# A change to a kernel

A Trainium2 kernel in Tile. Each change is traced through the code before it is run; then its result is given, and at the end why.

## The inputs

From the reference program:

~~~python
D_MODEL = 1024
BATCH = 1
SEQ = 512
DEPTH = 2
N_MIXERS = 4
RMS_EPS = 1e-6
LN_EPS = 1e-5
SSD_EXPAND = 2
SSD_D_INNER = SSD_EXPAND * D_MODEL
SSD_HEAD_DIM = 64
SSD_N_HEADS = SSD_D_INNER // SSD_HEAD_DIM
SSD_N_GROUPS = 8
SSD_HEADS_PER_GROUP = SSD_N_HEADS // SSD_N_GROUPS
SSD_D_STATE = 128
SSD_CONV = 4
SSD_CHUNK = 128
SSD_BC_DIM = SSD_N_GROUPS * SSD_D_STATE
SSD_CONV_DIM = SSD_D_INNER + 2 * SSD_BC_DIM
SSD_IN_DIM = SSD_D_INNER + SSD_CONV_DIM + SSD_N_HEADS
CONF_WIDTH = D_MODEL
CONF_KERNEL = 31
LRU_WIDTH = 1280
LRU_BLOCK = 256
LRU_N_BLOCKS = LRU_WIDTH // LRU_BLOCK
LRU_CONV = 4
LRU_C = 8.0
SGU_CHUNK = 128
SGU_FFN = 4 * D_MODEL
SGU_HALF = SGU_FFN // 2
SGU_GROUPS = 8
SGU_GROUP_DIM = SGU_HALF // SGU_GROUPS
FFN_HIDDEN = 2816
FFN_CONV = 3
_first_inputs = first_inputs
_narrow_inputs = first_inputs
DEPTH_2 = 1
MEM_LEN = 256
MLA_HEADS = 8
QK_NOPE = 64
QK_ROPE = 32
V_HEAD = 64
Q_LORA = 256
KV_LORA = 256
ROPE_THETA = 10000.0
Q_BLOCK = 128
S5_GROUP_CH = 16
def setup_inputs(seed=0):
    out = dict(first_inputs(seed))
    for name, value in second_inputs(seed + 1).items():
        if name != "x":
            out[name + "_2"] = value
    return out
def setup_inputs(seed=0):
    import zlib
    import numpy as np
    out = dict(_drawn_inputs(seed))
    spreads = {}
    factors = {}
    for name, (base, spread) in spreads.items():
        noise = np.random.default_rng([zlib.crc32(name.encode()), seed]).standard_normal(out[name].shape)
        drawn = base * np.exp(spread * noise) if base else spread * noise
        out[name] = __import__('jax').numpy.asarray(drawn.astype(out[name].dtype))
    for name, factor in factors.items():
        out[name] = (out[name] * factor).astype(out[name].dtype)
    return out
~~~

## The kernel

This version passes the check below. Parts that the changes do not touch are left out, as marked.

~~~python
from contextlib import ExitStack
import numpy as np
import concourse.bass as bass
import concourse.tile as tile
from concourse import mybir
from concourse._compat import with_exitstack
from concourse.masks import make_identity
F32 = mybir.dt.float32
F32R = mybir.dt.float32r
BF16 = mybir.dt.bfloat16
I32 = mybir.dt.int32
AF = mybir.ActivationFunctionType
ALU = mybir.AluOpType
AX = mybir.AxisListType
PSUM = bass.MemoryType.PSUM
DRAM = bass.MemoryType.DRAM
P = 128
S = 512
NT = S // P
D = 1024
KD = D // P
UNIT = 2048
RMS_EPS = 1e-6
LN_EPS = 1e-5
ALPHA = 2.0 ** 0.25
@with_exitstack
def tile_model(ctx: ExitStack, tc: tile.TileContext, a: dict, out: bass.AP, stop=None, start=None):
    nc = tc.nc
    V, A, G, T = nc.vector, nc.scalar, nc.gpsimd, nc.tensor
    const = ctx.enter_context(tc.tile_pool(name="const", bufs=1))
    misc = ctx.enter_context(tc.tile_pool(name="misc", bufs=2))
    pacc = ctx.enter_context(tc.tile_pool(name="pacc", bufs=4, space=PSUM))
    paux = ctx.enter_context(tc.tile_pool(name="paux", bufs=4, space=PSUM))
    dram = ctx.enter_context(tc.tile_pool(name="dram", bufs=1, space=DRAM))
    dense = ctx.enter_context(ExitStack())
    wp = dense.enter_context(tc.tile_pool(name="wp", bufs=3))
    xpool = dense.enter_context(tc.tile_pool(name="xpool", bufs=1))
    stream = dict(raw=(wp, 2), part=(wp, 2))
    def aux(shape, dt=F32):
        return paux.tile(shape, dt, name="aux", tag="aux")
    def bank():
        return pacc.tile([P, S], F32, name="ps", tag="acc")
    def copy(o, i):
        A.activation(out=o, in_=i, func=AF.Copy)
    ident = const.tile([P, P], F32, name="ident")
    make_identity(nc, ident)
    ones1 = const.tile([P, P], F32, name="ones1")
    V.memset(ones1, 1.0)
    ones_d = const.tile([P, P], F32, name="ones_d")
    V.memset(ones_d, 1.0 / D)
    cols = const.tile([P, 8], F32, name="cols")
# ... lines 52 to 54 left out
    vec_at, vec_list = {}, []
    def vec(name, ap):
        vec_at[name] = sum(x.shape[0] for x in vec_list)
        vec_list.append(ap)
    def rows(ap):
        return ap.rearrange("(r p) -> r p", p=P)
    for n in ("norm_mix", "norm_ffn"):
# ... lines 62 to 77 left out
    vtab = const.tile([P, n_blk * P], F32, name="vtab")
    def load_vectors():
        with tc.tile_pool(name="vload", bufs=3) as vp:
# ... lines 81 to 89 left out
            for b in range(n_blk):
                blk = vp.tile([P, P], F32, name="vb", tag="vb")
# ... lines 92 to 98 left out
    def vcol(name, j=0):
        c = vec_at[name] + j
        return vtab[:, c:c + 1]
    def wunit(pieces, n):
        (rp, nr), (pp, npt) = stream["raw"], stream["part"]
        raw = rp.tile([P, UNIT], F32, name="raw", tag="raw", bufs=nr)
        for f, ap in pieces:
            nc.sync.dma_start(out=f(raw), in_=ap)
        hi = pp.tile([P, UNIT], F32R, name="hi", tag="hi", bufs=npt)
        lo = pp.tile([P, UNIT], F32R, name="lo", tag="lo", bufs=npt)
        copy(hi[:, :n], raw[:, :n])
        V.tensor_sub(lo[:, :n], raw[:, :n], hi[:, :n].bitcast(F32))
        return hi, lo
    def wcols(w, k0, kt, *spans):
        n = sum(s for _, s in spans)
        pieces, at = [], 0
        for c0, s in spans:
            src = w[k0:k0 + kt * P, c0:c0 + s].rearrange("(k p) c -> p k c", p=P)
            pieces.append((lambda t, at=at, s=s: t[:, :kt * n].rearrange("p (k c) -> p k c", k=kt)[:, :, at:at + s], src))
            at += s
        return [x[:, :kt * n].rearrange("p (k c) -> p k c", k=kt) for x in wunit(pieces, kt * n)]
    def mm3(ps, ah, al, bh, bl, start, stop):
        T.matmul(ps, lhsT=ah, rhs=bh, start=start, stop=False)
        T.matmul(ps, lhsT=ah, rhs=bl, start=False, stop=False)
        T.matmul(ps, lhsT=al, rhs=bh, start=False, stop=stop)
    def lin_t(w, kt, spans, bh, bl, n=S):
        hi, lo = wcols(w, 0, kt, *spans)
        res = []
        for m in range(0, sum(s for _, s in spans), P):
            ps = bank()
            mt = min(P, hi.shape[2] - m)
            for k in range(kt):
                mm3(ps[:mt, :n], hi[:, k, m:m + mt], lo[:, k, m:m + mt], bh[:, k, :], bl[:, k, :],
                    k == 0, k == kt - 1)
            res.append(ps)
        return res
    def split(xh, xl, x):
        copy(xh, x)
        V.tensor_sub(xl, x, xh.bitcast(F32))
    def rstd_cols(tiles, inv, eps=None):
        pn = aux([P, NT])
        for t in range(NT):
            for i, x in enumerate(tiles):
                T.matmul(pn[:, t:t + 1], lhsT=x[:, t * P:(t + 1) * P], rhs=inv, start=i == 0,
                         stop=i == len(tiles) - 1)
        r = misc.tile([P, NT], F32, name="rn", tag="rn", bufs=4)
        A.activation(out=r, in_=pn, func=AF.Sqrt, bias=rms_eps if eps is None else eps)
        V.reciprocal(r, r)
        return r
    def over_rows(r):
        dg = misc.tile([P, NT, P], F32, name="dg", tag="dg", bufs=1)
        V.tensor_mul(dg, ident[:, None, :].to_broadcast([P, NT, P]), r[:, :, None].to_broadcast([P, NT, P]))
        pb = aux([P, S])
        T.matmul(pb, lhsT=ones1, rhs=dg.rearrange("p a b -> p (a b)"), start=True, stop=True)
        rb = misc.tile([P, S], F32, name="rb", tag="rb", bufs=2)
        copy(rb, pb)
        return rb
    class Squares:
        def __init__(self):
            self.n = 0
            self.acc = misc.tile([P, S], F32, name="acc", tag="acc", bufs=2)
        def add(self, x):
            if self.n == 0:
                A.activation(out=self.acc, in_=x, func=AF.Square)
            else:
                sq = misc.tile([P, S], F32, name="sq", tag="sq", bufs=2)
                A.activation(out=sq, in_=x, func=AF.Square)
                V.tensor_add(self.acc, self.acc, sq)
            self.n += 1
    def scaled_split(xh, xl, x, g):
        A.activation(out=xh, in_=x, func=AF.Copy, scale=g)
        V.scalar_tensor_tensor(xl, in0=x, scalar=g, in1=xh.bitcast(F32), op0=ALU.mult, op1=ALU.subtract)
    xh = xpool.tile([P, KD, S], F32R, name="xh")
    xl = xpool.tile([P, KD, S], F32R, name="xl")
    def first_block(hp):
        h = hp.tile([P, KD, S], F32, name="h")
        class Rms:
            def __init__(self, g):
                self.g, self.sq = g, Squares()
            def add(self, k):
                self.sq.add(h[:, k, :])
                scaled_split(xh[:, k, :], xl[:, k, :], h[:, k, :], vcol(self.g, k))
            def finish(self):
                return rstd_cols([self.sq.acc], inv_d)
        def conv_ffn(i, rs, after):
# ... lines 184 to 186 left out
            with tc.tile_pool(name="mid", bufs=1) as mp, tc.tile_pool(name="ffn", bufs=2) as fp:
                mh = mp.tile([P, 12, S], F32R, name="mh")
                ml = mp.tile([P, 12, S], F32R, name="ml")
                def conv(ps, j):
                    u = fp.tile([P, S], F32, name="u", tag="u", bufs=3)
                    V.tensor_mul(u, ps, rs)
                    y = fp.tile([P, S], F32, name="y", tag="y", bufs=4)
                    A.activation(out=y, in_=u, func=AF.Identity, bias=vcol(cb, j), scale=vcol(cw, 2 * 44 + j))
                    for d in (1, 2):
                        V.scalar_tensor_tensor(y[:, d:], in0=u[:, :S - d], scalar=vcol(cw, (2 - d) * 44 + j),
                                               in1=y[:, d:], op0=ALU.mult, op1=ALU.add)
                    return y
                for half, (m0, m1) in enumerate(((0, 12), (12, 22))):
                    nk = m1 - m0
                    for m in range(m0, m1, 2):
                        gate = []
                        for q, ps in enumerate(lin_t(up, KD, [(m * P, 2 * P)], xh, xl)):
                            y = conv(ps, m + q)
                            g = fp.tile([P, S], F32, name="g", tag="g", bufs=3)
# ... lines 206 to 225 left out
        def ssd(rs, after):
            w = a["a_in_proj"][0]
            NG, NH = 8, 32
            y_d = dram.tile([16, P, S], F32, name="y_d")
            with ExitStack():
                with tc.tile_pool(name="ssdc", bufs=1) as cp, tc.tile_pool(name="ssd", bufs=2) as sp:
                    tri = cp.tile([P, P], F32, name="tri")
                    G.affine_select(out=tri, in_=ones1, pattern=[[1, P]], compare_op=ALU.is_ge, fill=0.0,
                                    base=0, channel_multiplier=-1)
                    dsk2 = cp.tile([P, NH], F32, name="dsk2")
                    nc.sync.dma_start(out=dsk2, in_=a["a_d_skip"][0].partition_broadcast(P))
                    dsk = cp.tile([P, 16], F32, name="dsk")
                    V.tensor_copy(dsk[0:64], dsk2[0:64, 0::2])
                    V.tensor_copy(dsk[64:128], dsk2[64:128, 1::2])
                    hv = cp.tile([NH, 2], F32, name="hv")
# ... lines 241 to 243 left out
                    acsn = cp.tile([P, NT, NH], F32, name="acsn")
                    dtn = cp.tile([P, NT, NH], F32, name="dtn")
                    den = cp.tile([P, NT, NH], F32, name="den")
                    acs_d = dram.tile([NH, S], F32, name="acs_d")
                    with tc.tile_pool(name="ssdt", bufs=1) as tp:
# ... lines 249 to 252 left out
                        def t32(n):
                            return tp.tile([NH, S], F32, name=n)
# ... lines 255 to 285 left out
                    def conv(ps, j, name):
                        u = sp.tile([P, S], F32, name="u", tag="u", bufs=2)
                        V.tensor_mul(u, ps, rs)
                        o = sp.tile([P, S], F32, name=name, tag=name)
                        A.activation(out=o, in_=u, func=AF.Identity, bias=vcol("a_conv_b", j),
                                     scale=vcol("a_conv_w", 3 * 32 + j))
                        for d in (1, 2, 3):
                            V.scalar_tensor_tensor(o[:, d:], in0=u[:, :S - d],
                                                   scalar=vcol("a_conv_w", (3 - d) * 32 + j),
                                                   in1=o[:, d:], op0=ALU.mult, op1=ALU.add)
                        A.activation(out=o, in_=o, func=AF.Silu)
                        return o
                    def ch(x, c):
                        return x[:, c * P:(c + 1) * P]
                    for g in range(NG):
# ... lines 301 to 307 left out
                        for q in range(2):
                            z = sp.tile([P, S], F32, name=f"sz{q}", tag=f"sz{q}", bufs=1)
# ... lines 310 to 312 left out
                        rowb = sp.tile([P, 4, S], F32, name="rowb", tag="rowb", bufs=2)
                        nc.sync.dma_start(out=rowb, in_=acs_d[4 * g:4 * g + 4, :].partition_broadcast(P))
                        ebc = sp.tile([P, 4, S], F32, name="ebc", tag="ebc", bufs=1)
                        A.activation(out=ebc, in_=rowb, func=AF.Exp)
                        ela = sp.tile([P, 4, NT], F32, name="ela", tag="ela", bufs=2)
# ... lines 318 to 327 left out
                        cbm = sp.tile([P, NT, P], F32, name="cbm", tag="cbm", bufs=1)
# ... lines 329 to 331 left out
                        xdt = sp.tile([P, NT, 4, 64], F32, name="xdt", tag="xdt", bufs=1)
                        xw = sp.tile([P, NT - 1, 4, 64], F32, name="xw", tag="xw", bufs=1)
                        bn = sp.tile([P, NT - 1, P], F32, name="bn", tag="bn", bufs=1)
# ... lines 335 to 339 left out
                            def by_head(x):
                                return x[:, c, 4 * g:4 * g + 4][:, :, None].to_broadcast([P, 4, 64])
# ... lines 342 to 347 left out
                        for c in range(NT - 1):
# ... lines 349 to 351 left out
                            s = sp.tile([P, 4, 64], F32, name=f"st{c}", tag=f"st{c}", bufs=1)
# ... lines 353 to 374 left out
                with tc.tile_pool(name="ymid", bufs=1) as mp:
                    yh = mp.tile([P, 8, S], F32R, name="yh")
                    yl = mp.tile([P, 8, S], F32R, name="yl")
                    op = mp.tile([P, KD, S], F32, name="op")
                    wo = a["a_out_proj"][0]
                    for half, (bh, bl) in enumerate(((xh, xl), (yh, yl))):
                        for k in range(8):
                            yk = mp.tile([P, S], F32, name="yk", tag="yk", bufs=4)
# ... lines 383 to 399 left out
        def conformer(rs, after):
            with tc.tile_pool(name="conf", bufs=1) as cp:
                cc = cp.tile([P, KD, S], F32, name="cc")
                conformer_conv(rs, cc)
                conformer_out(cc, after)
        def conformer_conv(rs, cc):
            with tc.tile_pool(name="cft", bufs=2) as fp:
                gg = fp.tile([P, KD, 30 + S], F32, name="gg", bufs=1)
# ... lines 408 to 410 left out
                for m in range(0, KD, 2):
                    va = lin_t(w, KD, [(m * P, 2 * P)], xh, xl)
                    ua = []
                    for q in range(2):
                        u = fp.tile([P, S], F32, name="ua", tag="ua", bufs=3)
# ... lines 416 to 418 left out
                    for q in range(2):
                        j = m + q
                        u = fp.tile([P, S], F32, name="ug", tag="ug", bufs=2)
# ... lines 422 to 425 left out
                    for q in range(2):
                        j = m + q
                        gh = fp.tile([P, 30 + S], F32R, name="gh", tag="gh", bufs=1)
                        gl = fp.tile([P, 30 + S], F32R, name="gl", tag="gl", bufs=1)
                        split(gh, gl, gg[:, j, :])
                        pc = aux([P, S])
                        for i in range(npe):
                            k = 2 * i
                            wc = vcol("b_dw_w", k * KD + j)
                            dh = fp.tile([P, P], F32R, name="dh", tag="dh", bufs=2)
                            dl = fp.tile([P, P], F32R, name="dl", tag="dl", bufs=2)
# ... lines 437 to 445 left out
        def conformer_out(cc, after):
            with tc.tile_pool(name="cout", bufs=1) as cp:
                yh = cp.tile([P, KD, S], F32R, name="ch")
                yl = cp.tile([P, KD, S], F32R, name="cl")
# ... lines 450 to 467 left out
        with tc.tile_pool(name="xload", bufs=4) as lp:
            xs = []
            for t in range(NT):
                xt = lp.tile([P, D], F32, name="xt", tag="xt")
# ... lines 472 to 479 left out
        def dump():
            for k in range(KD):
                pt = aux([P, NT, P])
                o = misc.tile([P, NT, P], F32, name="dump", tag="dump", bufs=2)
                for t in range(NT):
                    T.transpose(pt[:, t, :], h[:, k, t * P:(t + 1) * P], ident)
                V.tensor_copy(o, pt)
                nc.sync.dma_start(out=out[0].rearrange("(t p) c -> p t c", p=P)[:, :, k * P:(k + 1) * P], in_=o)
        def begin(g):
            r = Rms(g)
            for k in range(KD):
                r.add(k)
            return r
# ... lines 493 to 522 left out
    def bcast_row(pool, ap, n, name, **kw):
        t = pool.tile([P, n], F32, name=name, **kw)
        nc.sync.dma_start(out=t, in_=ap.partition_broadcast(P))
        return t
    def layer_norm(x, g, b, sp, n=D):
        nb = n // S
        st = sp.tile([P, nb, 6], F32, name="lnst", tag="lnst", bufs=2)
        for i in range(nb):
            V.bn_stats(st[:, i, :], x[:, i * S:(i + 1) * S])
        mv = sp.tile([P, 2], F32, name="lnmv", tag="lnmv", bufs=2)
        V.bn_aggr(mv, st.rearrange("p a b -> p (a b)"))
        r = sp.tile([P, 1], F32, name="lnr", tag="lnr", bufs=2)
        A.activation(out=r, in_=mv[:, 1:2], func=AF.Sqrt, bias=ln_eps)
# ... lines 536 to 540 left out
    def turn_split(bh, bl, src, nt, k):
        pt = aux([P, nt, P])
        for t in range(nt):
            T.transpose(pt[:, t, :], src(t)[:, k * P:(k + 1) * P], ident)
        split(bh, bl, pt.rearrange("p a b -> p (a b)"))
    def sin_cos(sp, ang, cosv, sinv, shape, tag):
        k = sp.tile(shape, F32, name=tag + "k", tag=tag + "k", bufs=1)
# ... lines 548 to 553 left out
        V.tensor_scalar(k, k, magic, None, op0=ALU.add)
        V.tensor_scalar(k, k, magic, None, op0=ALU.subtract)
# ... lines 556 to 559 left out
        A.activation(out=sinv, in_=ang, func=AF.Sin)
        V.scalar_tensor_tensor(k, in0=ang, scalar=-1.0, in1=ang, op0=ALU.mult, op1=ALU.max)
        V.tensor_scalar(k, k, -1.0, float(np.pi / 2), op0=ALU.mult, op1=ALU.add)
        A.activation(out=cosv, in_=k, func=AF.Sin)
    def final_norm(h, r, x_d):
        rs = over_rows(r)
        with tc.tile_pool(name="xop", bufs=2) as sp:
# ... lines 567 to 569 left out
            for t in range(NT):
                xo = sp.tile([P, D], F32, name="xo", tag="xo")
# ... lines 572 to 578 left out
    def hybrid(rs, g_d):
        w_in = a["w_in_2"][0]
        q_d = dram.tile([8, 96, S], F32, name="q_d")
        k_d = dram.tile([8, 96, S], F32, name="k_d")
        with ExitStack() as st:
            s5 = st.enter_context(tc.tile_pool(name="s5", bufs=1))
            ut = s5.tile([P, 4, S], F32, name="ut")
            vn = s5.tile([P, NT, 8, 64], F32, name="vn")
            cmask = s5.tile([P, P], F32, name="cmask")
# ... lines 588 to 595 left out
            with tc.tile_pool(name="gate", bufs=2) as gp, tc.tile_pool(name="attw", bufs=2) as sp:
                at0 = sp.tile([P, 4, S], F32, name="at0", bufs=1)
                for m in range(0, 16, 2):
                    for q, ps in enumerate(lin_t(w_in, KD, [(1056 + m * P, 2 * P)], xh, xl)):
                        gt = gp.tile([P, S], F32, name="gt", tag="gt")
# ... lines 601 to 616 left out
    def mla_project(rs, w_in, q_d, k_d, vn):
        with tc.tile_pool(name="mlap", bufs=2) as sp:
# ... lines 619 to 623 left out
            krt = sp.tile([32, S], F32, name="krt", tag="krt", bufs=1)
            V.tensor_mul(krt, ps[:32], rs[:32])
            posi = sp.tile([P, NT], I32, name="posi", tag="posi", bufs=1)
            nc.sync.dma_start(out=posi, in_=a["positions_2"][0].rearrange("(t p) -> p t", p=P))
            pos = sp.tile([P, NT], F32, name="pos", tag="pos", bufs=1)
            V.tensor_copy(pos, posi)
            fr = sp.tile([P, 16], F32, name="fr", tag="fr", bufs=1)
# ... lines 631 to 633 left out
            ang = sp.tile([P, NT, 16], F32, name="ang", tag="ang", bufs=1)
            V.tensor_mul(ang, pos[:, :, None].to_broadcast([P, NT, 16]), fr[:, None, :].to_broadcast([P, NT, 16]))
            cosn = sp.tile([P, NT, 16], F32, name="cosn", bufs=1)
            sinn = sp.tile([P, NT, 16], F32, name="sinn", bufs=1)
            sin_cos(sp, ang, cosn, sinn, [P, NT, 16], "rope")
            def rope(x, c, s, shape):
                x1, x2 = x[..., 0:16], x[..., 16:32]
                tt = [sp.tile(shape, F32, name=f"rt{i}", tag=f"rt{i}", bufs=1) for i in range(4)]
                for t, u, v in zip(tt, (x1, x2, x2, x1), (c, s, c, s)):
                    V.tensor_mul(t, u, v)
                V.tensor_sub(x1, tt[0], tt[1])
                V.tensor_add(x2, tt[2], tt[3])
            krn = sp.tile([P, NT, 32], F32, name="krn", bufs=1)
# ... lines 647 to 651 left out
            for nm, c0, gn in (("q", 0, "q_norm_g_2"), ("kv", 256, "kv_norm_g_2")):
                fs = []
                for q, ps in enumerate(lin_t(w_in, KD, [(c0, 256)], xh, xl)):
                    f = sp.tile([P, S], F32, name="lat", tag="lat", bufs=2)
                    V.tensor_mul(f, ps, rs)
                    fs.append(f)
                lh = sp.tile([P, 2, S], F32R, name="lh", tag="lh", bufs=1)
                ll = sp.tile([P, 2, S], F32R, name="ll", tag="ll", bufs=1)
# ... lines 660 to 669 left out
                for t in range(NT):
                    tk = slice(t * P, (t + 1) * P)
                    xt = sp.tile([P, 8, 96], F32, name="qk", tag="qk", bufs=2)
# ... lines 673 to 688 left out
                    for h4 in (0, 4):
# ... lines 690 to 692 left out
                        xo = sp.tile([96, 4, P], F32, name="qko", tag="qko", bufs=2)
# ... lines 694 to 696 left out
    def attend(sp, hd, po, q_d, k_d, vn, cmask):
        sc = 96 ** -0.5
        qt = sp.tile([96, S], F32, name="qt", tag="qt")
        kt = sp.tile([96, S], F32, name="kt", tag="kt")
        nc.sync.dma_start(out=qt, in_=q_d[hd])
        nc.sync.dma_start(out=kt, in_=k_d[hd])
        for i in range(NT):
# ... lines 704 to 707 left out
            mx = sp.tile([P, 4], F32, name="mx", tag="mx", bufs=4)
            V.reduce_max(mx[:, 0:1], ps[:, :n], axis=AX.X)
            V.tensor_scalar(mx[:, 1:2], mx[:, 0:1], -sc, None, op0=ALU.mult)
            pr = sp.tile([P, S], F32, name="pr", tag="pr")
# ... lines 712 to 717 left out
            pp = sp.tile([P, S], F32, name="pp", tag="pp")
# ... lines 719 to 723 left out
    def s5_tables(s5):
        stt = s5.tile([P, 5, 16], F32, name="stt")
        bb = s5.tile([P, 2, 16, 16], F32, name="bb")
        rot = s5.tile([P, 2, 16, P], F32, name="rot")
        pw = s5.tile([P, 2, 16], F32, name="pw")
        par = s5.tile([P, 2], F32, name="par")
        cn = s5.tile([P, 4, 2, 64], F32, name="cn")
        onesf = ones1
        zt = [s5.tile([P, 2, P], F32, name=f"zt{i}") for i in range(2)]
        et = s5.tile([P, 4, 2, P], F32, name="et")
        cc = s5.tile([P, 2, P], F32, name="cc5")
# ... lines 735 to 737 left out
        with tc.tile_pool(name="s5t", bufs=1) as tp:
            def r16(name, src=None):
                t = tp.tile([16, P], F32, name=name)
                if src is not None:
                    nc.sync.dma_start(out=t, in_=src)
                return t
            are = r16("are", a["s5_a_re_2"][0].rearrange("(q g) p -> q (g p)", g=2))
            aim = r16("aim", a["s5_a_im_2"][0].rearrange("(q g) p -> q (g p)", g=2))
            ldt = tp.tile([16, 2], F32, name="ldt")
# ... lines 747 to 774 left out
            braw = tp.tile([P, 2, 16, 16], F32, name="braw")
            for i, nm in enumerate(("s5_b_re_2", "s5_b_im_2")):
                nc.sync.dma_start(out=braw[:, i], in_=a[nm][0].rearrange("(q g) p h -> (g p) q h", g=2))
            tb = tp.tile([P, 16, 16], F32, name="tb")
# ... lines 779 to 785 left out
            pid = tp.tile([P, 2], I32, name="pid")
# ... lines 787 to 793 left out
            pn = tp.tile([P, 4, 16], F32, name="pn")
# ... lines 795 to 797 left out
            rt_ = tp.tile([P, 2, 16, 64], F32, name="rtmp")
# ... lines 799 to 817 left out
    def s5_scan(sp, s5, ut, q):
# ... lines 819 to 830 left out
        py = s5["py"]
# ... lines 832 to 838 left out
        pt = aux([P, 2, P])
        for i in range(2):
            T.transpose(pt[:, i, :], z[:, i, :], ident)
        btt = sp.tile([P, 2, P], F32, name="btt", tag="btt")
# ... lines 843 to 848 left out
        v0, v1, w0, w1, ta = (sp.tile([P, NT, P], F32, name=x, tag=x, bufs=1) for x in ("s5a", "s5b", "s5c", "s5d", "s5e"))
# ... lines 850 to 855 left out
        mg = sp.tile([P, P], F32, name="mg", tag="mg")
        V.tensor_scalar(mg, s5["onesf"], s5["mag"][:, q:q + 1], None, op0=ALU.mult)
        ini = [0.0, 0.0]
        for c in range(NT):
            for w_, v_, i0 in ((w0, v0, ini[0]), (w1, v1, ini[1])):
                V.tensor_tensor_scan(w_[:, c, :], mg, v_[:, c, :], i0, op0=ALU.mult, op1=ALU.add)
            if c < NT - 1:
                i4 = sp.tile([P, 4], F32, name="i4", tag="i4", bufs=4)
# ... lines 864 to 883 left out
    def merge(xn, x_d, g_d):
        ath, atl, sh, sl = xh[:, 0:4, :], xl[:, 0:4, :], xh[:, 4:8, :], xl[:, 4:8, :]
        with tc.tile_pool(name="mrg", bufs=1) as mp:
            mh = mp.tile([P, KD, S], F32R, name="mgh")
            ml = mp.tile([P, KD, S], F32R, name="mgl")
            for m in range(0, KD, 2):
                ya = lin_t(a["w_mla_o_2"][0], 4, [(m * P, 2 * P)], ath, atl)
                ym = []
                for q in range(2):
                    g1 = mp.tile([P, S], F32, name="g1", tag="g1", bufs=2)
                    nc.sync.dma_start(out=g1, in_=g_d[m + q])
                    y = mp.tile([P, S], F32, name="ym", tag="ym", bufs=3)
# ... lines 896 to 902 left out
                for q in range(2):
                    g2 = mp.tile([P, S], F32, name="g2", tag="g2", bufs=2)
                    nc.sync.dma_start(out=g2, in_=g_d[8 + m + q])
                    u = mp.tile([P, S], F32, name="sgu", tag="sgu", bufs=2)
# ... lines 907 to 922 left out
    def lin_n(w, kt, bh, bl, done):
        for n0 in range(0, D, S):
            pss = [bank() for _ in range(NT)]
            for k0 in range(0, kt, 4):
                hi, lo = wcols(w, k0 * P, 4, (n0, S))
                for t in range(NT):
                    tk = slice(t * P, (t + 1) * P)
                    for k in range(4):
                        mm3(pss[t], bh[:, k0 + k, tk], bl[:, k0 + k, tk], hi[:, k, :], lo[:, k, :], k0 + k == 0,
                            k0 + k == kt - 1)
            for t in range(NT):
                done(t, n0, pss[t])
    def dump_t(u, k):
        pt = aux([P, NT, P])
        o = misc.tile([P, NT, P], F32, name="dump", tag="dump", bufs=1)
        for t in range(NT):
            T.transpose(pt[:, t, :], u[:, t * P:(t + 1) * P], ident)
        V.tensor_copy(o, pt)
        nc.sync.dma_start(out=out[0].rearrange("(t p) c -> p t c", p=P)[:, :, k * P:(k + 1) * P], in_=o)
    def dump_n(x):
        for t in range(NT):
            nc.sync.dma_start(out=out[0, t * P:(t + 1) * P, :], in_=x[:, t, :])
    def cross_attention(xn):
        M = 2
        with ExitStack() as st:
            cp = st.enter_context(tc.tile_pool(name="xat", bufs=1))
            sp = st.enter_context(tc.tile_pool(name="xaw", bufs=2))
            mem = cp.tile([P, M, D], F32, name="mem")
            mth = cp.tile([P, KD, M * P], F32R, name="mth")
            mtl = cp.tile([P, KD, M * P], F32R, name="mtl")
# ... lines 953 to 955 left out
            for k in range(KD):
# ... lines 957 to 959 left out
                mt = sp.tile([P, M * P], F32, name="mt", tag="mt")
# ... lines 961 to 963 left out
            kt = cp.tile([P, 4, M * P], F32, name="xkt")
            vn = cp.tile([P, M, S], F32, name="xvn")
# ... lines 966 to 978 left out
            qt = cp.tile([P, 4, S], F32, name="xqt")
# ... lines 980 to 982 left out
            oh = cp.tile([P, 4, S], F32R, name="xoh")
            ol = cp.tile([P, 4, S], F32R, name="xol")
            sc = P ** -0.5
            for hd in range(4):
                pp = sp.tile([P, M, S], F32, name="xpp", tag="xpp")
                for t2 in range(0, NT, 2):
# ... lines 989 to 992 left out
                    mx = sp.tile([P, 4, 2], F32, name="xmx", tag="xmx", bufs=3)
                    V.reduce_max(mx[:, 0, :], ps, axis=AX.X)
                    V.tensor_scalar(mx[:, 1, :], mx[:, 0, :], -sc, None, op0=ALU.mult)
                    pr = sp.tile([P, 2, M * P], F32, name="xpr", tag="xpr")
# ... lines 997 to 1012 left out
    NE, CAP = 64, 104
    N_OVER = -(-S // CAP) - 1
    def moe(xn):
        NR = 1 + S + P
        xr_d = dram.tile([NR, D], F32, name="xr_d")
        acc_d = dram.tile([NR, D], F32, name="acc_d")
        with ExitStack() as st:
            cp = st.enter_context(tc.tile_pool(name="moec", bufs=1, side="right"))
            stream["raw"] = (st.enter_context(tc.tile_pool(name="moer", bufs=1, side="right")), 4)
            with tc.tile_pool(name="route", bufs=1) as rp:
                zero = rp.tile([P, D], F32, name="zero")
                V.memset(zero, 0.0)
                for d in (xr_d, acc_d):
                    nc.sync.dma_start(out=d[0:1, :], in_=zero[0:1, :])
                    nc.sync.dma_start(out=d[S + 1:, :], in_=zero)
                for t in range(NT):
                    nc.sync.dma_start(out=xr_d[1 + t * P:1 + (t + 1) * P, :], in_=xn[:, t, :])
                idx, wgt, posm, rr, n_more, more = route(cp, rp)
                shared(rp, xn, acc_d)
            dense.close()
            with tc.tile_pool(name="moew", bufs=2) as sp:
                stream["part"] = (sp, 3)
                wgu, wdn = a["w_exp_gu_2"][0], a["w_exp_down_2"][0]
                for e in range(NE):
                    if e % 8 == 0:
                        slots(sp, [(posm[:, :, j], rr[:, :, j, :], None) for j in range(e, e + 8)], idx[:, e:e + 8],
                              wgt[:, e:e + 8])
                    expert(sp, xr_d, acc_d, idx[:, e:e + 1], wgt[:, e:e + 1], wgu[e], wdn[e])
                n = nc.values_load(n_more[0:1, 0:1], min_val=0, max_val=8 * S // CAP)
                with tc.For_i(0, n, 1) as j:
                    e = nc.values_load(more[0][0:1, bass.ds(j, 1)], engines=[mybir.EngineType.SP, mybir.EngineType.DVE],
                                       min_val=0, max_val=NE - 1)
                    pe = sp.tile([P, NT], F32, name="mpe", tag="mpe", bufs=1)
                    V.tensor_copy(pe, posm[:, :, bass.ds(e, 1)].rearrange("p t o -> p (t o)"))
                    re_ = sp.tile([P, NT, 5], BF16, name="mre", tag="mre", bufs=1)
                    V.tensor_copy(re_, rr[:, :, bass.ds(e, 1), :].rearrange("p t o c -> p t (o c)"))
                    off = sp.tile([P, 1], F32, name="mof", tag="mof", bufs=1)
                    V.tensor_copy(off, more[1][:, bass.ds(j, 1)])
                    i1 = sp.tile([CAP, 1], I32, name="mi1", tag="mi1", bufs=1)
                    w1 = sp.tile([CAP, 1], F32, name="mw1", tag="mw1", bufs=1)
                    slots(sp, [(pe, re_, off)], i1, w1)
                    expert(sp, xr_d, acc_d, i1, w1, wgu[bass.ds(e, 1)].rearrange("o k f -> (o k) f"),
                           wdn[bass.ds(e, 1)].rearrange("o k f -> (o k) f"))
                g3 = bcast_row(sp, a["ln3_g_2"][0], D, "ln3g", bufs=1)
                b3 = bcast_row(sp, a["ln3_b_2"][0], D, "ln3b", bufs=1)
                for t in range(NT):
                    y = sp.tile([P, D], F32, name="fy", tag="fy", bufs=4)
                    nc.sync.dma_start(out=y, in_=acc_d[1 + t * P:1 + (t + 1) * P, :])
                    if stop != "ff":
                        layer_norm(y, g3, b3, sp)
                    nc.sync.dma_start(out=out[0, t * P:(t + 1) * P, :], in_=y)
    def route(cp, rp):
        ps = lin_t(a["w_router_2"][0], KD, [(0, NE)], xh, xl)[0]
        lg = rp.tile([NE, S], F32, name="lg")
        copy(lg, ps[:NE])
        pt = aux([P, NT, NE])
        for t in range(NT):
            T.transpose(pt[:, t, :], lg[:, t * P:(t + 1) * P], ident[:NE, :NE])
        sc, sel, wm = (rp.tile([P, NT, NE], F32, name=n) for n in ("rsc", "rsel", "rwm"))
        A.activation(out=sc, in_=pt, func=AF.Sigmoid)
        rb = bcast_row(rp, a["router_bias_2"][0], NE, "rb64")
        V.tensor_add(sel, sc, rb[:, None, :].to_broadcast([P, NT, NE]))
        t8 = rp.tile([P, NT, 8, 8], F32, name="t8")
# ... lines 1076 to 1078 left out
        gs = rp.tile([P, NT, 8], F32, name="gs")
        V.tensor_add(gs, t8[:, :, :, 0], t8[:, :, :, 1])
        before = rp.tile([P, 8, 8], F32, name="before")
        G.affine_select(out=before, in_=ones1[:, 0:64].rearrange("p (i j) -> p i j", i=8), pattern=[[1, 8], [-1, 8]],
                        compare_op=ALU.is_gt, fill=0.0, base=0, channel_multiplier=0)
        cmp_ = rp.tile([P, NT, 8, 8], F32, name="cmp")
        eq = rp.tile([P, NT, 8, 8], F32, name="ceq")
        gj = gs[:, :, None, :].to_broadcast([P, NT, 8, 8])
        gi = gs[:, :, :, None].to_broadcast([P, NT, 8, 8])
        V.tensor_tensor(cmp_, gj, gi, op=ALU.is_gt)
        V.tensor_tensor(eq, gj, gi, op=ALU.is_equal)
        V.tensor_mul(eq, eq, before[:, None].to_broadcast([P, NT, 8, 8]))
        V.tensor_add(cmp_, cmp_, eq)
        rank = rp.tile([P, NT, 8], F32, name="grank")
        V.reduce_sum(rank, cmp_, axis=AX.X)
        V.tensor_scalar(rank, rank, 3.5, None, op0=ALU.is_lt)
        V.tensor_scalar(rank, rank, 1.0, 1e30, op0=ALU.subtract, op1=ALU.mult)
        V.tensor_add(sel.rearrange("p t (g e) -> p t g e", g=8), sel.rearrange("p t (g e) -> p t g e", g=8),
                     rank[:, :, :, None].to_broadcast([P, NT, 8, 8]))
        best = rp.tile([P, NT, 8], F32, name="best")
        rest = rp.tile([P, NT, NE], F32, name="rest")
# ... lines 1100 to 1102 left out
        mask = rp.tile([P, NT, NE], F32, name="rmask")
        V.tensor_tensor(mask, rest, sel, op=ALU.not_equal)
        V.tensor_mul(wm, sc, mask)
        ws = rp.tile([P, NT], F32, name="rws")
        V.reduce_sum(ws, wm, axis=AX.X)
        V.reciprocal(ws, ws)
        V.tensor_mul(wm, wm, ws[:, :, None].to_broadcast([P, NT, NE]))
        V.tensor_scalar(wm, wm, 2.5, None, op0=ALU.mult)
        mb = rp.tile([P, NT, NE], BF16, name="rmb")
        V.tensor_copy(mb, mask)
        ob = rp.tile([P, P], BF16, name="rob")
        V.memset(ob, 1.0)
        ub = rp.tile([P, P], BF16, name="rub")
        G.affine_select(out=ub, in_=ob, pattern=[[1, P]], compare_op=ALU.is_gt, fill=0.0, base=0, channel_multiplier=-1)
# ... lines 1117 to 1122 left out
        posm = cp.tile([P, NT, NE], F32, name="posm")
        V.scalar_tensor_tensor(posm, in0=mask, scalar=-far, in1=pp, op0=ALU.mult, op1=ALU.add)
        V.tensor_scalar(posm, posm, far, None, op0=ALU.add)
        rr = cp.tile([P, NT, NE, 5], BF16, name="rr")
        pcol = rp.tile([P, 1], F32, name="pcol")
        G.iota(pcol, pattern=[[0, 1]], base=1, channel_multiplier=1, allow_small_or_imprecise_dtypes=True)
# ... lines 1129 to 1138 left out
        fl = rp.tile([P, N_OVER, NE], F32, name="mfl")
# ... lines 1140 to 1142 left out
        one = rp.tile([P, N_OVER * NE], F32, name="mone")
        V.memset(one, 1.0)
        cs = rp.tile([P, N_OVER * NE], F32, name="mcs")
        V.tensor_tensor_scan(cs, one, f1, 0.0, op0=ALU.mult, op1=ALU.add)
        n_more = cp.tile([P, 1], I32, name="nmore")
        V.tensor_copy(n_more, cs[:, N_OVER * NE - 1:])
        ev = rp.tile([P, N_OVER, NE], F32, name="mev")
        bv = rp.tile([P, N_OVER, NE], F32, name="mbv")
        G.iota(ev, pattern=[[0, N_OVER], [1, NE]], base=0, channel_multiplier=0, allow_small_or_imprecise_dtypes=True)
        G.iota(bv, pattern=[[CAP, N_OVER], [0, NE]], base=CAP, channel_multiplier=0, allow_small_or_imprecise_dtypes=True)
        hit = rp.tile([P, N_OVER * NE], F32, name="mhit")
        V.scalar_tensor_tensor(hit, in0=cs, scalar=pcol, in1=f1, op0=ALU.is_equal, op1=ALU.mult)
        lst = rp.tile([P, 2], F32, name="mlst")
# ... lines 1156 to 1159 left out
        dg = rp.tile([P, 2, P], F32, name="mdg")
# ... lines 1161 to 1164 left out
        more_e = cp.tile([P, P], I32, name="more_e")
        more_b = cp.tile([P, P], F32, name="more_b")
        V.tensor_copy(more_e, pl[:, 0, :])
        V.tensor_copy(more_b, pl[:, 1, :])
        idx = cp.tile([CAP, NE], I32, name="idx")
        wgt = cp.tile([CAP, NE], F32, name="wgt")
        return idx, wgt, posm, rr, n_more, (more_e, more_b)
    irow = const.tile([P, P], F32, name="irow")
    G.iota(irow, pattern=[[1, P]], base=0, channel_multiplier=0, allow_small_or_imprecise_dtypes=True)
    pad = const.tile([P, 1], F32, name="pad")
    G.iota(pad, pattern=[[0, 1]], base=S + 1, channel_multiplier=1, allow_small_or_imprecise_dtypes=True)
    def slots(sp, experts, idx, wgt):
        n = len(experts)
        pi = aux([P, n, 8])[:CAP]
        for j, (pos, r, off) in enumerate(experts):
            oh = sp.tile([P, NT, CAP], BF16, name="oh", tag="oh", bufs=2)
            for t in range(NT):
                if off is not None:
                    V.tensor_scalar(oh[:, t, :], irow[:, :CAP], off, pos[:, t:t + 1], op0=ALU.add, op1=ALU.is_equal)
                else:
                    V.tensor_scalar(oh[:, t, :], irow[:, :CAP], pos[:, t:t + 1], None, op0=ALU.is_equal)
            for t in range(NT):
                T.matmul(pi[:, j, 0:5], lhsT=oh[:, t, :], rhs=r[:, t, :], start=t == 0, stop=t == NT - 1)
        v = sp.tile([CAP, n, 5], F32, name="slv", tag=f"slv{n}", bufs=2)
        V.tensor_copy(v, pi[:, :, 0:5])
        row = sp.tile([CAP, n], F32, name="slr", tag=f"slr{n}", bufs=2)
        V.tensor_add(row, v[:, :, 0], v[:, :, 1])
        emp = sp.tile([CAP, n], F32, name="sle", tag=f"sle{n}", bufs=2)
        V.tensor_scalar(emp, row, 0.0, pad[:CAP], op0=ALU.is_equal, op1=ALU.mult)
        V.tensor_add(idx, row, emp)
        V.tensor_add(wgt, v[:, :, 2], v[:, :, 3])
        V.tensor_add(wgt, wgt, v[:, :, 4])
    def shared(sp, xn, acc_d):
        hh = sp.tile([P, 2, S], F32R, name="shh")
        hl = sp.tile([P, 2, S], F32R, name="shl")
        w = a["w_sh_gu_2"][0]
        gs = []
        for ps in lin_t(w, KD, [(0, 256)], xh, xl):
            g = sp.tile([P, S], F32, name="shg", tag="shg", bufs=2)
            A.activation(out=g, in_=ps, func=AF.Silu)
            gs.append(g)
        for q, ps in enumerate(lin_t(w, KD, [(256, 256)], xh, xl)):
            V.tensor_mul(gs[q], gs[q], ps)
            split(hh[:, q, :], hl[:, q, :], gs[q])
        hi, lo = wcols(a["w_sh_down_2"][0], 0, 2, (0, D))
        for t in range(NT):
            tk = slice(t * P, (t + 1) * P)
            for n0 in (0, S):
                ps = bank()
                for k in range(2):
                    mm3(ps, hh[:, k, tk], hl[:, k, tk], hi[:, k, n0:n0 + S], lo[:, k, n0:n0 + S], k == 0, k == 1)
                x = xn[:, t, n0:n0 + S]
                if stop == "ff":
                    V.tensor_copy(x, ps)
                else:
                    V.scalar_tensor_tensor(x, in0=x, scalar=ALPHA, in1=ps, op0=ALU.mult, op1=ALU.add)
            nc.sync.dma_start(out=acc_d[1 + t * P:1 + (t + 1) * P, :], in_=xn[:, t, :])
    def expert(sp, xr_d, acc_d, idx, wgt, wgu, wdn):
        IO = bass.IndirectOffsetOnAxis
        xg = sp.tile([CAP, D], F32, name="xg", tag="xg", bufs=3)
        G.indirect_dma_start(out=xg, out_offset=None, in_=xr_d, in_offset=IO(ap=idx, axis=0))
        gh = sp.tile([P, KD, CAP], F32R, name="gh", tag="gh", bufs=2)
        gl = sp.tile([P, KD, CAP], F32R, name="gl", tag="gl", bufs=2)
        for k4 in range(0, KD, 4):
            pt = aux([P, 4, CAP])
            for k in range(4):
                T.transpose(pt[:, k, :], xg[:, (k4 + k) * P:(k4 + k + 1) * P], ident[:CAP, :CAP])
            split(gh[:, k4:k4 + 4, :], gl[:, k4:k4 + 4, :], pt)
        ps = bank()[:CAP]
        for k4 in range(0, KD, 4):
            hi, lo = wcols(wgu, k4 * P, 4, (0, S))
            for k in range(4):
                mm3(ps, gh[:, k4 + k, :], gl[:, k4 + k, :], hi[:, k, :], lo[:, k, :], k4 + k == 0, k4 + k == KD - 1)
        hx = sp.tile([CAP, 256], F32, name="hx", tag="hx", bufs=2)
        A.activation(out=hx, in_=ps[:, 0:256], func=AF.Silu)
        V.tensor_mul(hx, hx, ps[:, 256:512])
        pt = aux([P, 2, CAP])
        for k in range(2):
            T.transpose(pt[:, k, :], hx[:, k * P:(k + 1) * P], ident[:CAP, :CAP])
        hh = sp.tile([P, 2, CAP], F32R, name="ehh", tag="ehh", bufs=2)
        hl = sp.tile([P, 2, CAP], F32R, name="ehl", tag="ehl", bufs=2)
        split(hh, hl, pt)
        hi, lo = wcols(wdn, 0, 2, (0, D))
        y = sp.tile([CAP, D], F32, name="ey", tag="ey", bufs=3)
        for n0 in (0, S):
            ps = bank()[:CAP]
            for k in range(2):
                mm3(ps, hh[:, k, :], hl[:, k, :], hi[:, k, n0:n0 + S], lo[:, k, n0:n0 + S], k == 0, k == 1)
            A.activation(out=y[:, n0:n0 + S], in_=ps, func=AF.Copy, scale=wgt)
        G.indirect_dma_start(out=acc_d, out_offset=IO(ap=idx, axis=0), in_=y, in_offset=None, compute_op=ALU.add)
    def moe_inputs(xn):
        for k in range(KD):
            turn_split(xh[:, k, :], xl[:, k, :], lambda t: xn[:, t, :], NT, k)
    if start == "moe":
        xn = dense.enter_context(tc.tile_pool(name="xnp", bufs=1)).tile([P, NT, D], F32, name="xn")
# ... lines 1260 to 1264 left out
    x_d = dram.tile([NT, P, D], F32, name="x_d")
    g_d = dram.tile([16, P, S], F32, name="g_d")
    with tc.tile_pool(name="hp", bufs=1, side="right") as hp:
# ... lines 1268 to 1272 left out
    xn = dense.enter_context(tc.tile_pool(name="xnp", bufs=1)).tile([P, NT, D], F32, name="xn")
# ... lines 1274 to 1276 left out
    with tc.tile_pool(name="ln", bufs=1) as lp:
# ... lines 1278 to 1285 left out
    with tc.tile_pool(name="ln", bufs=1) as lp:
# ... lines 1287 to 1293 left out
_OUT = ((1, 512, 1024), "float32")
def kernel(**inputs):
# ... lines 1296 to 1299 left out
    for name, x in inputs.items():
# ... lines 1301 to 1304 left out
        aps[name] = nc.dram_tensor(f"in_{name}_dram", x.shape, mybir.dt.from_np(x.dtype), kind="ExternalInput").ap()
    out = nc.dram_tensor("out_0_dram", _OUT[0], mybir.dt.from_np(np.dtype(_OUT[1])), kind="ExternalOutput").ap()
# ... lines 1307 to 1311 left out
~~~

## The check

Each version is built for the chip and then run in the instruction-level simulator with its race detector on. The run must end, and the outputs must be finite and agree with the reference within bounds. A version can fail by a data race, a semaphore race, a deadlock, NaN or inf, wrong values, a read of memory that it has not written, or a refusal by the build. The simulator fills memory that was never written with NaN and refuses most reads of bytes that still belong to an earlier tile. Tile gives a tile its slot at its first write; tiles of one tag take their slots in the order in which the code first writes them, while other ready work may be reordered; a deadlock over slots is found when the kernel is built.

## Change 1, to the kernel above

~~~diff
--- before.py
+++ after.py
@@ -1031,13 +1031,19 @@
                 shared(rp, xn, acc_d)
             dense.close()
             with tc.tile_pool(name="moew", bufs=2) as sp:
-                stream["part"] = (sp, 3)
+                stream["part"] = (sp, 6)
                 wgu, wdn = a["w_exp_gu_2"][0], a["w_exp_down_2"][0]
-                for e in range(NE):
-                    if e % 8 == 0:
-                        slots(sp, [(posm[:, :, j], rr[:, :, j, :], None) for j in range(e, e + 8)], idx[:, e:e + 8],
-                              wgt[:, e:e + 8])
-                    expert(sp, xr_d, acc_d, idx[:, e:e + 1], wgt[:, e:e + 1], wgu[e], wdn[e])
+                ready = {}
+                for e in range(-1, NE):
+                    f = e + 1
+                    if f < NE:
+                        if f % 8 == 0:
+                            slots(sp, [(posm[:, :, j], rr[:, :, j, :], None) for j in range(f, f + 8)], idx[:, f:f + 8],
+                                  wgt[:, f:f + 8])
+                        ready[f] = expert_rows(sp, xr_d, idx[:, f:f + 1]), expert_weights(wgu[f], wdn[f])
+                    if e >= 0:
+                        xg, ws = ready.pop(e)
+                        expert(sp, acc_d, xg, idx[:, e:e + 1], wgt[:, e:e + 1], ws)
                 n = nc.values_load(n_more[0:1, 0:1], min_val=0, max_val=8 * S // CAP)
                 with tc.For_i(0, n, 1) as j:
                     e = nc.values_load(more[0][0:1, bass.ds(j, 1)], engines=[mybir.EngineType.SP, mybir.EngineType.DVE],
@@ -1051,8 +1057,9 @@
                     i1 = sp.tile([CAP, 1], I32, name="mi1", tag="mi1", bufs=1)
                     w1 = sp.tile([CAP, 1], F32, name="mw1", tag="mw1", bufs=1)
                     slots(sp, [(pe, re_, off)], i1, w1)
-                    expert(sp, xr_d, acc_d, i1, w1, wgu[bass.ds(e, 1)].rearrange("o k f -> (o k) f"),
-                           wdn[bass.ds(e, 1)].rearrange("o k f -> (o k) f"))
+                    ws = expert_weights(wgu[bass.ds(e, 1)].rearrange("o k f -> (o k) f"),
+                                        wdn[bass.ds(e, 1)].rearrange("o k f -> (o k) f"))
+                    expert(sp, acc_d, expert_rows(sp, xr_d, i1), i1, w1, ws)
                 g3 = bcast_row(sp, a["ln3_g_2"][0], D, "ln3g", bufs=1)
                 b3 = bcast_row(sp, a["ln3_b_2"][0], D, "ln3b", bufs=1)
                 for t in range(NT):
@@ -1219,10 +1226,14 @@
                 else:
                     V.scalar_tensor_tensor(x, in0=x, scalar=ALPHA, in1=ps, op0=ALU.mult, op1=ALU.add)
             nc.sync.dma_start(out=acc_d[1 + t * P:1 + (t + 1) * P, :], in_=xn[:, t, :])
-    def expert(sp, xr_d, acc_d, idx, wgt, wgu, wdn):
-        IO = bass.IndirectOffsetOnAxis
+    IO = bass.IndirectOffsetOnAxis
+    def expert_weights(wgu, wdn):
+        return [wcols(wgu, 0, 4, (0, S)), wcols(wgu, 4 * P, 4, (0, S)), wcols(wdn, 0, 2, (0, D))]
+    def expert_rows(sp, xr_d, idx):
         xg = sp.tile([CAP, D], F32, name="xg", tag="xg", bufs=3)
         G.indirect_dma_start(out=xg, out_offset=None, in_=xr_d, in_offset=IO(ap=idx, axis=0))
+        return xg
+    def expert(sp, acc_d, xg, idx, wgt, ws):
         gh = sp.tile([P, KD, CAP], F32R, name="gh", tag="gh", bufs=2)
         gl = sp.tile([P, KD, CAP], F32R, name="gl", tag="gl", bufs=2)
         for k4 in range(0, KD, 4):
@@ -1232,7 +1243,7 @@
             split(gh[:, k4:k4 + 4, :], gl[:, k4:k4 + 4, :], pt)
         ps = bank()[:CAP]
         for k4 in range(0, KD, 4):
-            hi, lo = wcols(wgu, k4 * P, 4, (0, S))
+            hi, lo = ws[k4 // 4]
             for k in range(4):
                 mm3(ps, gh[:, k4 + k, :], gl[:, k4 + k, :], hi[:, k, :], lo[:, k, :], k4 + k == 0, k4 + k == KD - 1)
         hx = sp.tile([CAP, 256], F32, name="hx", tag="hx", bufs=2)
@@ -1244,7 +1255,7 @@
         hh = sp.tile([P, 2, CAP], F32R, name="ehh", tag="ehh", bufs=2)
         hl = sp.tile([P, 2, CAP], F32R, name="ehl", tag="ehl", bufs=2)
         split(hh, hl, pt)
-        hi, lo = wcols(wdn, 0, 2, (0, D))
+        hi, lo = ws[2]
         y = sp.tile([CAP, D], F32, name="ey", tag="ey", bufs=3)
         for n0 in (0, S):
             ps = bank()[:CAP]
~~~

### Trace

1. The diff, hunk by hunk.
   - `moe`: `stream["part"]` goes from `(sp, 3)` to `(sp, 6)`, which affects tags `hi` and `lo` in pool `moew`.
   - The static loop becomes `for e in range(-1, NE)` with `f = e + 1`, a dictionary `ready`, and the gather and weights of `f` issued before the compute of `e`.
   - The `For_i` body calls `expert_weights`, then `expert_rows`, then `expert`.
   - `IO` moves out to `tile_model`'s scope. `expert_weights` makes three `wcols` calls, and `expert_rows` writes tag `xg` (bufs=3).
   - `expert` reads `ws[k4 // 4]` and `ws[2]` in place of its own `wcols` calls.

2. Names. `IO = bass.IndirectOffsetOnAxis` stands at the level of the nested functions, above the printed `if start == "moe":` section. It is bound when the body reaches it, before that section. `expert_rows` returns `xg`, and `expert` takes `xg` and `ws` as parameters. The remaining names `idx`, `wgt` and `acc_d` are passed. No name lacks a value.

3. Index values on the static loop.
   - Trip e=-1: f=0, `f % 8 == 0`, so `slots` fills `idx[:, 0:8]`. Then the gather reads `idx[:, 0:1]`, and nothing is computed.
   - Trip e=7: f=8, `slots` fills columns 8 to 15, the gather reads column 8, then expert 7 scatters with column 7. These columns are disjoint, and columns 0 to 7 were written at e=-1.
   - Trip e=63: f=64, so the guard `if f < NE` skips the prefetch. `ready.pop(63)` was stored at e=62.
   - Every index is written before it is read.

4. DRAM order. Does the earlier gather pass a write it depends on? The gather reads `xr_d`, and the scatter with `compute_op=ALU.add` writes `acc_d`. These are two tensors, and `xr_d` is written only in the `route` part. The scatters remain in order e=0,1,2,... on `acc_d`, with the same dependency tracking on that tensor. No new conflict.

5. Slots of `hi` and `lo`: can the look-ahead deadlock? Each expert takes three units. Units 0, 1, 2 belong to expert 0 and 3, 4, 5 to expert 1; both sets are written before expert 0's matmuls are traced. With 6 slots, all fit.
   - At e=1, the units of expert 2 (6, 7, 8) need three freed slots, and those of units 0, 1, 2 suffice. Their last readers are expert 0's matmuls, traced at e=0, which need units 0 to 2, `gh`/`gl`, `ehh`/`ehl` and PSUM.
   - No unit waits on a matmul that comes later in the code. `raw` with 4 slots is freed by `copy` and `tensor_sub` at once. `xg` has at most two live of 3 slots.
   - No cycle.

6. The dynamic loop. One trip uses three units of 6 slots, one `xg`, and the same PSUM tiles as before. `i1` is written by `slots` before `expert_rows(sp, xr_d, i1)` reads it. The weights come first in code order but depend only on `e`, which is loaded for SP. Closed.

7. PSUM. `paux` and `pacc` keep four buffers each. `aux` in `slots` for f=8 precedes expert 7's `aux` tiles in code, and is evacuated by `V.tensor_copy(v, ...)`, needing nothing of expert 7. Accumulation in `ps` keeps `k4 + k == 0` as start and `KD - 1` as stop, with `ws[0]` holding rows 0 to 511 and `ws[1]` rows 512 to 1023, as `wcols(wgu, 4 * P, 4, (0, S))` says. `ws[2]` is the down projection. The values match the old order.

8. Space: does the pool growth fit? `hi` and `lo` are `[P, UNIT]` in 4-byte elements: 2048 × 4 = 8192 bytes per partition. Six of each is 2 × 6 × 8192 = 98304, against 49152 before; growth is 49152 bytes. Pool `moew`, from the printed tags, in bytes per partition:
   - `hi`, `lo`: 98304
   - `xg`: 3 × 4096 = 12288
   - `gh`, `gl`: 2 tags × 2 × (8 × 104 × 4 = 3328) = 13312
   - `oh`: 2 × (4 × 104 × 2 = 832) = 1664
   - `hx`: 2 × 1024 = 2048
   - `ehh`, `ehl`: 2 × 2 × 832 = 3328
   - `ey`: 3 × 4096 = 12288
   - `ln3g`, `ln3b`: 2 × 4096 = 8192
   - `fy`: 4 × 4096 = 16384
   - Sum: 167808, before small tags such as `slv8`, `slr8`, `mpe`, `lnst`.

9. What else lives at that moment. `dense.close()` has released `wp`, `xpool` and `xnp`; `route` has closed. Still open:
   - `moer`: `raw` 4 × 8192 = 32768.
   - `moec`: `posm` 4 × 64 × 4 = 1024, `rr` 4 × 64 × 5 × 2 = 2560, `more_e` and `more_b` 512 each, `idx` and `wgt` 256 each, `nmore` 32 padded: 5152.
   - `misc`: `rn` 4 × 32 = 128, `dg` 2048, `rb` 4096, `acc` 4096, `sq` 4096: 14464.
   - `const`: `ident`, `ones1`, `ones_d`, `irow` 4 × 512 = 2048, `cols` and `pad` 64, plus `vtab` of `n_blk * 512`, whose `n_blk` is in left-out lines. It has at least the columns that `vcol` indexes: `a_conv_w` 128 and `b_dw_w` 248 give three blocks, 1536. At least 3648.

10. Total without the unseen parts: 167808 + 32768 + 5152 + 14464 + 3648 = 223840 bytes. The Trainium skill's SBUF page gives 224 KiB active on trn2 and about 208 KiB usable once the 16 KiB scratch for DMA descriptors is reserved: 212992. The sum is 10848 bytes above that, with small tags and further `vtab` blocks still to add. Before the change the same sum is 174688, well inside.

11. Could the sum be overstated? Tags of one pool placed without `offset=`, as here, hold separate slots, so `fy` and `ln3g` do not reuse the slots of `hi`. `misc` and `const` are opened on the context of the whole kernel and never closed earlier. Even leaving out `const` altogether gives 220192, still over 212992. A limit of the full 229376 bytes would be a way out, but the SBUF page takes the 16 KiB scratch off it, so the reserve applies here.

12. Weighing. Order, names, slots, PSUM and values of the pipelined loop all close. The certain fault is space: `stream["part"] = (sp, 6)` brings the `moe` section to at least 223840 bytes per partition against about 212992. Allocation is decided at build, before any instruction runs. The forecast is that the build refuses the kernel for lack of SBUF; the remaining doubt is the exact usable limit.

Verdict before the run: the build refuses it (chance of passing: 12 in 100).

### Result

The version was refused by the build.

~~~text
ValueError: Not enough space for pool "moew" with 164.9375 kb per partition, max_allocated=0 in MemoryType.SB. There was 151.125 kb per partition left
  Pool allocated at kernel.py:1033
  line 1319, in kernel: tile_model(tc, aps, out)
~~~

## Trying a fix

Steps 8 to 12 found this fault: `moew` needs 164.9375 kb, step 8's 167808 bytes plus small tags, against 151.125 kb left. The shortfall is 13.8125 kb. `ln3g`, `ln3b` and `fy` hold 24 kb beside the expert tiles but serve only afterwards, so they can have their own pool.

~~~diff
--- before.py
+++ after.py
@@ -1061,4 +1061,5 @@
                                         wdn[bass.ds(e, 1)].rearrange("o k f -> (o k) f"))
                     expert(sp, acc_d, expert_rows(sp, xr_d, i1), i1, w1, ws)
+            with tc.tile_pool(name="moef", bufs=2) as sp:
                 g3 = bcast_row(sp, a["ln3_g_2"][0], D, "ln3g", bufs=1)
                 b3 = bcast_row(sp, a["ln3_b_2"][0], D, "ln3b", bufs=1)
~~~

Taking 24 kb out brings `moew` to at most 140.9375 kb, about 10 kb under the 151.125 kb left, with all six slots of `hi` and `lo` kept. `moef` opens after `moew` closes and reuses its bytes, so its first loads must wait for the last expert's uses, which Tile tracks. The pipelined loop has not run yet and could hide an ordering fault, but the trace found its indices, slots and values sound. Passing is likely. Chance of passing: 88 in 100.

The patched version passed the check.

The run confirms that 24 kb out of `moew` is enough and that the pipelined loop with six slots builds and agrees with the reference in the simulator; the patched version was not run on a chip. The patch cures the fault and keeps the whole change.

## Why change 1 failed

The build reserves a pool as a whole: the slots of all its tags placed without `offset=` count together, whether or not their tiles are in use at the same time, and the sum must fit beside the pools still open. The message shows this rule, and the sizes come from the code. Before the change `stream["part"] = (sp, 3)` kept `moew` at 119744 bytes, so the tiles of the last layer norm could share the pool.

The trace in hindsight. The forecast was right, for the right cause. Steps 8 to 10 decided it, and they hold.

Step 10's excess of 10848 was a floor. With 1088 bytes of small tags it becomes 11936, and the message gives 14144, so at most 2208 bytes lay in parts the trace could not see, such as further `vtab` blocks, if the limit is 212992.

Step 9 rested on left-out lines for `n_blk`, and said so. The refusal alone does not settle step 11's doubt about a 229376-byte limit: under that limit the parts the trace could not see would have to hold 18592 bytes instead of 2208.

The refusal said nothing on the order, slots and values in steps 3 to 7, since no program was built. The patched version keeps those lines and passed, which bears them out in the simulator, the slot order of step 5 with six slots included. For step 6 it shows that the dynamic loop builds; how many trips the loop made depends on `n_more`, which is not printed.

To carry over. When a change raises `bufs` of a large tag, add up every tag of that pool in bytes, including those used only after its loop, and set the total against what the pools still open leave over.
